# A change to a kernel

A Trainium2 kernel in Tile for eight cores. Each change is traced through the code before it is run; then its result is given, and at the end why.

## The inputs

From the reference program:

~~~python
D_MODEL = 2048
BATCH = 1
SEQ = 512
DEPTH = 1
CHUNK = 64
HEAD_DIM = 128
N_HEADS_SB = 8
N_HEADS_FOX = 8
W_SB = N_HEADS_SB * HEAD_DIM
W_FOX = N_HEADS_FOX * HEAD_DIM
MIX_WIDTH = W_SB + W_FOX
IN_COLS = 3 * W_SB + 3 * W_FOX + N_HEADS_FOX
D_FF = 4 * D_MODEL
Q_BLOCK = 128
EPS = 1e-6
kernel_name = "hybrid_stickbreaking_fox_block"
_drawn_inputs = setup_float32
def setup_float32(seed: int = 0) -> dict:
    key = jax.random.key(0)
    ks = jax.random.split(key, 12)
    f32 = jnp.float32
    x = jax.random.normal(ks[0], (BATCH, SEQ, D_MODEL), f32)
    g_attn = 1.0 + 0.05 * jax.random.normal(ks[1], (DEPTH, D_MODEL), f32)
    w_in = jax.random.normal(ks[2], (DEPTH, D_MODEL, IN_COLS), f32) * D_MODEL ** -0.5
    b_f = jax.random.uniform(ks[3], (DEPTH, N_HEADS_FOX), f32, 1.0, 4.0)
    g_out_sb = 1.0 + 0.05 * jax.random.normal(ks[4], (DEPTH, W_SB), f32)
    g_out_fox = 1.0 + 0.05 * jax.random.normal(ks[5], (DEPTH, W_FOX), f32)
    w_out = jax.random.normal(ks[6], (DEPTH, MIX_WIDTH, D_MODEL), f32) * MIX_WIDTH ** -0.5
    g_mlp = 1.0 + 0.05 * jax.random.normal(ks[7], (DEPTH, D_MODEL), f32)
    w_up = jax.random.normal(ks[8], (DEPTH, D_MODEL, D_FF), f32) * D_MODEL ** -0.5
    w_down = jax.random.normal(ks[9], (DEPTH, D_FF, D_MODEL), f32) * D_FF ** -0.5
    g_final = 1.0 + 0.05 * jax.random.normal(ks[10], (D_MODEL,), f32)
    return {"x": x, "g_attn": g_attn, "w_in": w_in, "b_f": b_f,
            "g_out_sb": g_out_sb, "g_out_fox": g_out_fox, "w_out": w_out,
            "g_mlp": g_mlp, "w_up": w_up, "w_down": w_down, "g_final": g_final}
def setup_float32(seed=0):
    import zlib
    import numpy as np
    out = dict(_drawn_inputs(seed))
    spreads = {}
    factors = {}
    for name, (base, spread) in spreads.items():
        noise = np.random.default_rng([zlib.crc32(name.encode()), seed]).standard_normal(out[name].shape)
        drawn = base * np.exp(spread * noise) if base else spread * noise
        out[name] = __import__('jax').numpy.asarray(drawn.astype(out[name].dtype))
    for name, factor in factors.items():
        out[name] = (out[name] * factor).astype(out[name].dtype)
    return out
def setup_inputs():
    return {k: jnp.asarray(v).astype(jnp.bfloat16) for k, v in setup_float32(0).items()}
~~~

## The kernel

This version passes the check below.

~~~python
import numpy as np
from concourse import mybir, bass
BF = mybir.dt.bfloat16
F32 = mybir.dt.float32
ACT = mybir.ActivationFunctionType
OP = mybir.AluOpType
AX = mybir.AxisListType
EPS = 1e-6
SCALE = 128 ** -0.5
BIG = -1.0e30
def input_shard_spec():
    a = ("core_a", "core_b", "hbm")
    return {"w_up": (None, None, a), "w_down": (None, a, None)}
def kernel(tc, ins, outs):
    nc = tc.nc
    x, w_in, w_out = ins["x"], ins["w_in"], ins["w_out"]
    w_up, w_down = ins["w_up"], ins["w_down"]
    out = outs[0]
    G8 = [list(range(8))]
    sp_pid = nc.sync.partition_id()
    tab = np.zeros((128, 16), np.float32)
    for p in range(128):
        tab[p, p % 16] = 1.0
    tab_d = nc.inline_tensor(tab)
    from contextlib import ExitStack
    es = ExitStack()
    with es:
        cp = es.enter_context(tc.sbuf_pool(name="cp", bufs=1))
        wp = es.enter_context(tc.sbuf_pool(name="wp", bufs=1))
        rp = es.enter_context(tc.sbuf_pool(name="rp", bufs=1))
        sp = es.enter_context(tc.sbuf_pool(name="sp", bufs=2))
        pp = es.enter_context(tc.psum_pool(name="pp", bufs=1))
        def ps(shape, dt=F32):
            return pp.tile(shape, dt, tag="mm", name="mm", bufs=2)
        def pz(shape, dt=F32):
            return pp.tile(shape, dt, tag="pz", name="pz", bufs=4)
        def pt_(shape, dt=F32):
            return pp.tile(shape, dt, tag="pt", name="pt", bufs=2)
        nc.scalar.preload_act_table_set("natural_log_exp_and_others")
        es.enter_context(tc.manual_schedule(engines={mybir.EngineType.PE, mybir.EngineType.DVE, mybir.EngineType.Activation, mybir.EngineType.SP}))
        early = tc.sbuf_pool(name="early", bufs=1)
        ep = early.__enter__()
        xr = cp.tile([128, 2048], BF, name="xr")
        nc.sync.dma_start(out=xr[0:64, :],
                          in_=x[0].rearrange("(b c t) d -> b c t d", b=4, c=8)[:, bass.ds(sp_pid, 1)]
                          .rearrange("b o t d -> b (o t) d"))
        xs0 = ep.tile([128, 16, 64], BF, name="xs0")
        def load_w(dst, col, n=128, parts=1, sel=None):
            st = 16 // parts
            for a in range(0, 16, st) if sel is None else (sel * st,):
                nc.sync.dma_start(
                    out=dst[:, a:a + st, :],
                    in_=w_in[0, a * 128:(a + st) * 128, bass.ds(sp_pid * n + col, n)]
                    .rearrange("(k p) c -> p k c", p=128))
        wq_s = ep.tile([128, 16, 128], BF, name="wq_s")
        wk_s = ep.tile([128, 16, 128], BF, name="wk_s")
        wq_f = ep.tile([128, 16, 128], BF, name="wq_f")
        wk_f = ep.tile([128, 16, 128], BF, name="wk_f")
        wvf = ep.tile([128, 16, 129], BF, name="wvf")
        wvs = ep.tile([128, 16, 128], BF, name="wvs")
        grow = cp.tile([50, 128], BF, name="grow")
        nc.scalar.dma_start(out=grow[0:16, :], in_=ins["g_attn"][0].rearrange("(k p) -> k p", p=128))
        nc.scalar.dma_start(out=grow[16:32, :], in_=ins["g_mlp"][0].rearrange("(k p) -> k p", p=128))
        nc.scalar.dma_start(out=grow[34:50, :], in_=ins["g_final"][:].rearrange("(k p) -> k p", p=128))
        load_w(wq_s[:], 0, parts=2)
        load_w(wk_s[:], 1024, parts=2, sel=0)
        tabs = cp.tile([128, 16], F32, name="tabs")
        bfr = cp.tile([128, 1], BF, name="bfr")
        wo = wp.tile([128, 2, 2048], BF, name="wo")
        wu = [wp.tile([128, 16, 256], BF, name=f"wu{c}") for c in range(4)]
        def loads_1():
            load_w(wk_s[:], 1024, parts=2, sel=1)
        def loads_2():
            load_w(wq_f[:], 3072)
            load_w(wvf[:, :, 0:128], 5120)
            nc.sync.dma_start(out=grow[32:33, :], in_=ins["g_out_sb"][0:1, bass.ds(sp_pid * 128, 128)])
            nc.sync.dma_start(out=grow[33:34, :], in_=ins["g_out_fox"][0:1, bass.ds(sp_pid * 128, 128)])
            load_w(wvf[:, :, 128:129], 6144, 1)
            nc.sync.dma_start(out=bfr[:], in_=ins["b_f"][0, bass.ds(sp_pid, 1)].partition_broadcast(128))
            load_w(wk_f[:], 4096)
            load_w(wvs[:], 2048)
            nc.sync.dma_start(out=tabs[:], in_=tab_d[:])
            nc.sync.dma_start(out=wo[:, 0, :], in_=w_out[0, bass.ds(sp_pid * 128, 128), :])
            nc.sync.dma_start(out=wo[:, 1, :], in_=w_out[0, bass.ds(sp_pid * 128 + 1024, 128), :])
            for c in range(4):
                nc.sync.dma_start(out=wu[c][:], in_=w_up[0, :, c * 256:(c + 1) * 256].rearrange("(k p) c -> p k c", p=128))
        wz = cp.tile([128, 512], BF, name="wz")
        nc.vector.memset(wz[:], 0.0)
        nc.vector.memset(xr[64:128, :], 0.0)
        g = nc.gpsimd
        ones = cp.tile([128, 128], BF, name="ones")
        g.memset(ones[:], 1.0)
        ident = cp.tile([128, 128], BF, name="ident")
        g.affine_select(out=ident[:], in_=ones[:], pattern=[[-1, 128]], compare_op=OP.is_equal,
                        fill=0.0, base=0, channel_multiplier=1)
        onesf = cp.tile([128, 128], F32, name="onesf")
        g.memset(onesf[:], 1.0)
        identf = cp.tile([128, 128], F32, name="identf")
        g.affine_select(out=identf[:], in_=onesf[:], pattern=[[-1, 128]], compare_op=OP.is_equal,
                        fill=0.0, base=0, channel_multiplier=1)
        epsb = cp.tile([128, 1], F32, name="epsb")
        g.memset(epsb[:], EPS)
        zer = cp.tile([128, 512], BF, name="zer")
        g.memset(zer[:], 0.0)
        nones = cp.tile([128, 128], BF, name="nones")
        g.memset(nones[:], -1.0)
        ntx = cp.tile([128, 128], BF, name="ntx")
        g.affine_select(out=ntx[:], in_=nones[:], pattern=[[1, 128]], compare_op=OP.is_ge,
                        fill=0.0, base=0, channel_multiplier=-1)
        mq = cp.tile([128, 128], BF, name="mq")
        g.affine_select(out=mq[:], in_=zer[:, 0:128], pattern=[[-1, 128]], compare_op=OP.is_ge,
                        fill=BIG, base=0, channel_multiplier=1)
        negm = cp.tile([128, 2, 256], BF, name="negm")
        g.affine_select(out=negm[:], in_=zer[:].rearrange("p (a b) -> p a b", a=2), pattern=[[-128, 2], [1, 256]],
                        compare_op=OP.is_gt, fill=BIG, base=0, channel_multiplier=-1)
        ntri = cp.tile([128, 128], BF, name="ntri")
        g.affine_select(out=ntri[:], in_=nones[:], pattern=[[-1, 128]], compare_op=OP.is_ge,
                        fill=0.0, base=0, channel_multiplier=1)
        rsel = cp.tile([128, 2, 128], BF, name="rsel")
        for b in range(2):
            g.memset(rsel[:, b, :], 0.0)
            for r in range(b, 4, 2):
                g.affine_select(out=rsel[:, b, :], in_=rsel[:, b, :], pattern=[[0, 128]], compare_op=OP.not_equal,
                                fill=1.0, base=-r, channel_multiplier=1)
        tmask = cp.tile([128, 16], F32, name="tmask")
        g.affine_select(out=tmask[:], in_=onesf[:, 0:16], pattern=[[-8, 16]], compare_op=OP.is_ge,
                        fill=0.0, base=0, channel_multiplier=1)
        g.affine_select(out=tmask[:], in_=tmask[:], pattern=[[8, 16]], compare_op=OP.is_ge,
                        fill=0.0, base=7, channel_multiplier=-1)
        bf32 = cp.tile([128, 1], F32, name="bf32")
        esel = cp.tile([128, 16], BF, name="esel")
        def warm(n, w=512):
            if n:
                p = pt_([128, 512])
                for _ in range(n):
                    nc.tensor.matmul(p[:, 0:w], lhsT=wz[:, 0:128], rhs=wz[:, 0:w], start=True, stop=True)
        warm(7)
        gT = cp.tile([128, 16], F32, name="gT")
        gp = pt_([128, 64], BF)
        nc.tensor.transpose(gp[:, 0:16], grow[0:16, :], ident[0:16, 0:16])
        nc.vector.tensor_copy(gT[:], gp[:, 0:16])
        hh = [rp.tile([128, 2, 8, 16, 16], BF, name=f"hh{h}") for h in range(2)]
        xrT = cp.tile([128, 16, 64], BF, name="xrT")
        def hview(pc):
            return hh[pc // 2][:, pc % 2].rearrange("p r a c -> p r (a c)")
        def hT(k, b0, b1):
            v = hview(k // 4).rearrange("p r (k b t) -> p k b r t", k=4, b=4)[:, k % 4]
            return v[:, b0] if b1 == b0 + 1 else v[:, b0:b1]
        hC = ep.tile([128, 16, 4, 128], BF, name="hC")
        def relayout(pc):
            nc.vector.tensor_copy(
                hC[:, pc * 4:pc * 4 + 4].rearrange("p k b (r t) -> p (k b) r t", r=8),
                hview(pc).rearrange("p r (kb t) -> p kb r t", t=16))
        def norm_x(cc):
            sq = ep.tile([128, 16, 64], BF, name="xsq")
            tmp = ep.tile([128, 16, 64], F32, name="xtmp")
            tp = []
            for a in range(4):
                p = pz([128, 8, 64])
                for k in range(8):
                    kk = (a % 2) * 8 + k
                    nc.tensor.matmul(p[:, k, :], lhsT=xr[:, kk * 128:(kk + 1) * 128], rhs=ident[:, 0:64],
                                     start=(k == 0), stop=True, skip_group_check=True)
                w = slice((a % 2) * 8, (a % 2) * 8 + 8)
                if a < 2:
                    nc.scalar.activation(sq[:, w, :], p[:], ACT.Square)
                else:
                    nc.vector.tensor_tensor(out=tmp[:, w, :], in0=p[:],
                                            in1=gT[:, w].unsqueeze(2).to_broadcast([128, 8, 64]), op=OP.mult)
                    tp.append(p)
            pss = pt_([128, 64])
            for k in range(16):
                nc.tensor.matmul(pss[:], lhsT=ones[:], rhs=sq[:, k, :], start=(k == 0), stop=(k == 15))
            rl = ep.tile([128, 64], F32, name="rl")
            nc.scalar.activation(rl[:], pss[:], ACT.Ln, bias=epsb[:], scale=1.0 / 2048)
            rb = ep.tile([128, 64], F32, name="rb")
            nc.scalar.activation(rb[:], rl[:], ACT.Exp, scale=-0.5)
            for pc in range(4):
                w = slice(pc * 4, pc * 4 + 4)
                nc.vector.tensor_tensor(out=xs0[:, w, :], in0=tmp[:, w, :],
                                        in1=rb[:].unsqueeze(1).to_broadcast([128, 4, 64]), op=OP.mult)
                inc = cc.remote_dma_broadcast_einops(hview(pc), xs0[:, w, :].rearrange("p k f -> p (k f)"),
                                                     remote_sem=cc.sems[8 + pc], repeat="R p f -> S p R f")
                cc.wait_inc(cc.sems[8 + pc], inc, acquire=[hview(pc)])
                if pc == 1:
                    nc.vector.tensor_copy(wk_s[0:1, 8, 0:1], xs0[0:1, 7, 0:1])
                    loads_1()
            nc.vector.tensor_copy(wq_f[0:1, 0, 0:1], xs0[0:1, 15, 0:1])
            loads_2()
            for a in range(2):
                nc.scalar.activation(xrT[:, a * 8:(a + 1) * 8, :], tp[a][:], ACT.Copy)
        gT2 = cp.tile([128, 34], F32, name="gT2")
        def gains2():
            gp2 = pt_([128, 64], BF)
            nc.tensor.transpose(gp2[:, 0:50], grow[:, :], ident[0:50, 0:50])
            nc.vector.tensor_copy(gT2[:], gp2[:, 16:50])
        qs = cp.tile([128, 512], BF, name="qs")
        ks = cp.tile([128, 512], BF, name="ks")
        qf = cp.tile([128, 512], BF, name="qf")
        kf = cp.tile([128, 512], BF, name="kf")
        vs = [cp.tile([128, 128], BF, name=f"vs{i}") for i in range(4)]
        vf = [cp.tile([128, 128], BF, name=f"vf{i}") for i in range(4)]
        fl = [cp.tile([128, 2], F32, name=f"fl{h}") for h in range(2)]
        def qkv_pair():
            pq, pk = ps([128, 512]), ps([128, 512])
            for pc in range(4):
                for p, w in ((pq, wq_s), (pk, wk_s)):
                    for k in range(pc * 4, pc * 4 + 4):
                        nc.tensor.matmul(p[:], lhsT=w[:, k, :], rhs=hT(k, 0, 4), start=(k == 0), stop=(k == 15))
                relayout(pc)
            nc.vector.tensor_scalar(out=qs[:], in0=pq[:], scalar1=SCALE, scalar2=None, op0=OP.mult)
            nc.scalar.activation(ks[:], pk[:], ACT.Copy)
        def qkv_t(dst, w, h, sc, act=False):
            p = ps([128, 256])
            for k in range(16):
                nc.tensor.matmul(p[:], lhsT=w[:, k, :], rhs=hT(k, 2 * h, 2 * h + 2), start=(k == 0), stop=(k == 15))
            o = dst[:, h * 256:(h + 1) * 256]
            if sc:
                nc.vector.tensor_scalar(out=o, in0=p[:], scalar1=SCALE, scalar2=None, op0=OP.mult)
            elif act:
                nc.scalar.activation(o, p[:], ACT.Copy)
            else:
                nc.vector.tensor_copy(o, p[:])
        def qkv_v(i, fox_side):
            h, b = i // 2, i % 2
            n = 129 if fox_side else 128
            w = wvf if fox_side else wvs
            p = ps([128, n])
            for k in range(16):
                nc.tensor.matmul(p[:], lhsT=hC[:, k, i, :], rhs=w[:, k, :], start=(k == 0), stop=(k == 15))
            if fox_side:
                nc.scalar.activation(fl[h][:, b:b + 1], p[:, 128:129], ACT.Identity, bias=bf32[:])
                nc.scalar.activation(vf[i][:], p[:, 0:128], ACT.Copy)
            else:
                nc.vector.tensor_copy(vs[i][:], p[:])
        lfs = []
        crow = [cp.tile([128, 128], BF, name=f"crow{h}") for h in range(2)]
        chls = [cp.tile([128, 128], BF, name=f"chl{h}") for h in range(2)]
        for h in range(2):
            g.memset(chls[h][:], 0.0)
        def gates(h):
            ab = sp.tile([128, 2], F32, tag="g_ab", name="g_ab")
            nc.scalar.activation(ab[:], fl[h][:], ACT.Abs)
            e = sp.tile([128, 2], F32, tag="g_e", name="g_e")
            nc.scalar.activation(e[:], ab[:], ACT.Exp, scale=-1.0)
            l = sp.tile([128, 2], F32, tag="g_l", name="g_l")
            nc.scalar.activation(l[:], e[:], ACT.Ln, bias=1.0)
            yield
            lf = sp.tile([128, 2], F32, tag="g_lf", name="g_lf")
            nc.vector.scalar_tensor_tensor(out=lf[:], in0=fl[h][:], scalar=0.0, in1=l[:], op0=OP.min, op1=OP.subtract)
            hib = cp.tile([128, 2], BF, name=f"lfh{h}")
            nc.vector.tensor_copy(hib[:], lf[:])
            lob = cp.tile([128, 2], BF, name=f"lfl{h}")
            nc.vector.tensor_tensor(out=lob[:], in0=lf[:], in1=hib[:], op=OP.subtract)
            lfs.append((hib, lob))
            yield
            cps = pt_([128, 2])
            for b in range(2):
                i = 2 * h + b
                for j in range(i + 1):
                    for t in range(2):
                        nc.tensor.matmul(cps[:, b:b + 1], lhsT=(ntx if j == i else nones)[:],
                                         rhs=lfs[j // 2][t][:, j % 2:j % 2 + 1], start=(b == 0 and j == 0 and t == 0),
                                         stop=True, skip_group_check=True)
            chl = chls[h]
            nc.vector.tensor_copy(chl[:, 0:2], cps[:])
            nc.vector.tensor_tensor(out=chl[:, 2:4], in0=cps[:], in1=chl[:, 0:2], op=OP.subtract)
            yield
            tp = pt_([128, 128], BF)
            nc.tensor.transpose(tp[:], chl[:], ident[:])
            nc.vector.tensor_copy(crow[h][:], tp[:])
        mixT = cp.tile([128, 4, 2, 128], BF, name="mixT")
        def head_out(h, head, o, rs):
            ss = sp.tile([128, 2], F32, tag="hss", name="hss", bufs=3)
            for b in range(2):
                junk = sp.tile([128, 128], BF, tag="hj", name="hj")
                nc.scalar.activation(junk[:], o[:, b, :], ACT.Square, accum_out=ss[:, b:b + 1],
                                     **({} if rs is None else {"scale": rs[:, b:b + 1]}))
            lnv = sp.tile([128, 2], F32, tag="hln", name="hln", bufs=3)
            nc.scalar.activation(lnv[:], ss[:], ACT.Ln, bias=epsb[:], scale=1.0 / 128)
            r = sp.tile([128, 2], F32, tag="hr", name="hr", bufs=3)
            nc.scalar.activation(r[:], lnv[:], ACT.Exp, scale=-0.5)
            yield
            on = sp.tile([128, 2, 128], BF, tag="on", name="on", bufs=3)
            for b in range(2):
                if rs is None:
                    nc.vector.tensor_scalar(out=on[:, b, :], in0=o[:, b, :], scalar1=r[:, b:b + 1], scalar2=None,
                                            op0=OP.mult)
                else:
                    nc.vector.tensor_scalar(out=on[:, b, :], in0=o[:, b, :], scalar1=r[:, b:b + 1],
                                            scalar2=rs[:, b:b + 1], op0=OP.mult, op1=OP.mult)
            yield
            tp = pt_([128, 2, 128], BF)
            for b in range(2):
                nc.tensor.transpose(tp[:, b, :], on[:, b, :], ident[:])
            nc.vector.tensor_scalar(out=mixT[:, 2 * h:2 * h + 2, head, :], in0=tp[:],
                                    scalar1=gT2[:, 16 + head:17 + head], scalar2=None, op0=OP.mult)
        def sb(h):
            n2 = h + 1
            q = qs[:, h * 256:(h + 1) * 256]
            zp, hi, lo, abt = {}, {}, {}, {}
            for jp in reversed(range(n2)):
                z = pz([128, 2, 256])
                for jj in range(2):
                    j = 2 * jp + jj
                    w = slice(128 if j == 2 * h + 1 else 0, 256)
                    nc.tensor.matmul(z[:, jj, w], lhsT=ks[:, j * 128:(j + 1) * 128], rhs=q[:, w], start=(jj == 0),
                                     stop=True, skip_group_check=True)
                if jp == h:
                    nc.tensor.matmul(z[:, 0, 0:128], lhsT=ident[:], rhs=negm[:, 0, 0:128], start=False, stop=True,
                                     skip_group_check=True)
                    nc.tensor.matmul(z[:, 1, :], lhsT=ident[:], rhs=negm[:, 1, :], start=False, stop=True,
                                     skip_group_check=True)
                zp[jp] = z
            def chain(jp):
                ab = sp.tile([128, 2, 256], F32, tag="ab", name="ab")
                nc.scalar.activation(ab[:], zp[jp][:], ACT.Abs)
                nc.scalar.activation(ab[:], ab[:], ACT.Exp, scale=-1.0)
                nc.scalar.activation(ab[:], ab[:], ACT.Ln, bias=1.0)
                abt[jp] = ab
            def split(jp):
                s = sp.tile([128, 2, 256], F32, tag="spl", name="spl")
                nc.vector.scalar_tensor_tensor(out=s[:], in0=zp[jp][:], scalar=0.0, in1=abt[jp][:], op0=OP.max, op1=OP.add)
                th = sp.tile([128, 2, 256], BF, tag="sphi", name="sphi", bufs=3)
                nc.vector.tensor_copy(th[:], s[:])
                tl = sp.tile([128, 2, 256], BF, tag="splo", name="splo", bufs=3)
                nc.vector.tensor_tensor(out=tl[:], in0=s[:], in1=th[:], op=OP.subtract)
                hi[jp] = th
                lo[jp] = tl
            chain(h)
            yield
            if h:
                chain(0)
                yield
            split(h)
            yield
            aT = {}
            for jp in reversed(range(n2)):
                if jp < h:
                    split(jp)
                    yield
                z = zp[jp]
                for jj in range(2):
                    j = 2 * jp + jj
                    seq = [(jq, t) for jq in range(j, 2 * n2) for t in ((hi, lo) if jq == j else (hi,))]
                    for jq, t in seq:
                        w = slice(128 if jq == 2 * h + 1 else 0, 256)
                        nc.tensor.matmul(z[:, jj, w], lhsT=(ntri[:] if jq == j else nones[:]),
                                         rhs=t[jq // 2][:, jq % 2, w], start=False, stop=True,
                                         skip_group_check=True)
                a = sp.tile([128, 2, 256], BF, tag="aT", name="aT", bufs=3)
                nc.scalar.activation(a[:], z[:], ACT.Exp)
                aT[jp] = a
                if jp:
                    yield
            yield
            o = pt_([128, 2, 128])
            for b in range(2):
                i = 2 * h + b
                for j in range(i + 1):
                    nc.tensor.matmul(o[:, b, :], lhsT=aT[j // 2][:, j % 2, b * 128:(b + 1) * 128], rhs=vs[j][:],
                                     start=(b == 0 and j == 0), stop=True, skip_group_check=True)
            yield from head_out(h, 0, o, None)
        def fox(h):
            nm = sp.tile([128, 2], F32, tag="nm", name="nm")
            p = sp.tile([128, 2, 512], BF, tag="pf", name="pf")
            s = sp.tile([128, 2], F32, tag="psm", name="psm")
            zs = []
            z = None
            for b in range(2):
                i = 2 * h + b
                nk = (i + 1) * 128
                if b == 0 or h:
                    z = pz([128, 512])
                    off = 0
                else:
                    off = 128
                first = off == 0
                zz = z[:, off:off + nk]
                nc.tensor.matmul(zz, lhsT=qf[:, i * 128:(i + 1) * 128], rhs=kf[:, 0:nk], start=first, stop=True,
                                 skip_group_check=True)
                for j in range(i + 1):
                    nc.tensor.matmul(zz[:, j * 128:(j + 1) * 128], lhsT=rsel[:, j % 2, :], rhs=crow[j // 2][:],
                                     start=False, stop=True, skip_group_check=True)
                nc.tensor.matmul(zz[:, i * 128:nk], lhsT=ident[:], rhs=mq[:], start=False, stop=True,
                                 skip_group_check=True)
                zs.append(zz)
            for b in range(2):
                nc.vector.tensor_reduce(out=nm[:, b:b + 1], in_=zs[b], axis=AX.X, op=OP.max, negate=True)
            yield
            for b in range(2):
                nk = (2 * h + b + 1) * 128
                nc.scalar.activation(p[:, b, 0:nk], zs[b], ACT.Exp, bias=nm[:, b:b + 1], accum_out=s[:, b:b + 1])
            yield
            n = 4 * h + 3
            tp = (pz if h else pt_)([128, n, 128], BF)
            idx = [(b, j) for b in range(2) for j in range(2 * h + b + 1)]
            for m, (b, j) in enumerate(idx):
                nc.tensor.transpose(tp[:, m, :], p[:, b, j * 128:(j + 1) * 128], ident[:])
            pT = sp.tile([128, 7, 128], BF, tag="pT", name="pT")
            nc.vector.tensor_copy(pT[:, 0:n, :], tp[:])
            rs = sp.tile([128, 2], F32, tag="prs", name="prs")
            nc.vector.reciprocal(rs[:], s[:])
            yield
            o = (pz if h else pt_)([128, 2, 128])
            for m, (b, j) in enumerate(idx):
                nc.tensor.matmul(o[:, b, :], lhsT=pT[:, m, :], rhs=vf[j][:], start=(m == 0), stop=True,
                                 skip_group_check=True)
            yield from head_out(h, 1, o, rs)
        def fin_gen(gn):
            for _ in gn:
                pass
        rcv = [rp.tile([128, 2048], BF, name=f"rcv{b}") for b in range(4)]
        wT = [cp.tile([128, 16, 16], F32, name=f"wT{b}") for b in range(4)]
        ev2 = [cp.tile([128, 1], F32, name=f"ev2_{b}") for b in range(4)]
        def a2a(cc, sem, dst, src):
            inc = cc.remote_dma_broadcast_einops(dst[:], src[:], remote_sem=sem, rearrange="R (S t) f -> S (R t) f")
            cc.wait_inc(sem, inc, acquire=[dst[:]])
        def outproj(i, hook=None, act=(0, 2)):
            pt = sp.tile([128, 2048], BF, tag="part", name="part", bufs=2)
            for c in range(4):
                p = (ps, pz)[c % 2]([128, 512])
                for hd in range(2):
                    nc.tensor.matmul(p[:], lhsT=mixT[:, i, hd, :], rhs=wo[:, hd, c * 512:(c + 1) * 512],
                                     start=(hd == 0), stop=(hd == 1))
                if c in act:
                    nc.scalar.activation(pt[:, c * 512:(c + 1) * 512], p[:], ACT.Copy)
                else:
                    nc.vector.tensor_copy(pt[:, c * 512:(c + 1) * 512], p[:])
                if hook is not None and c in hook:
                    hook[c]()
            return pt
        def send(cc, i, pt):
            a2a(cc, cc.sems[i], rcv[i], pt)
        w3 = []
        def colsum(sq):
            part = sp.tile([128, 16], F32, tag="cs", name="cs")
            nc.vector.tensor_reduce(out=part[:], in_=sq[:].rearrange("p k t -> p t k"), axis=AX.X, op=OP.add)
            return part
        def pick(gs):
            jk = sp.tile([128, 16], F32, tag="pj", name="pj")
            t = sp.tile([128, 1], F32, tag="pk", name="pk")
            nc.vector.tensor_tensor_reduce(out=jk[:], in0=gs, in1=tmask[:], scale=1.0, scalar=0.0, op0=OP.mult,
                                           op1=OP.add, accum_out=t[:])
            return t
        def bk(t):
            return t.unsqueeze(1).to_broadcast([128, 16, 16])
        def bt(t):
            return t.unsqueeze(2).to_broadcast([128, 16, 16])
        def mid(cc, i):
            h, b = i // 2, i % 2
            y = pz([128, 16, 16])
            if i == 1:
                for k in range(16):
                    nc.tensor.matmul(y[:, k, :], lhsT=xr[:, k * 128:(k + 1) * 128], rhs=ident[:, i * 16:(i + 1) * 16],
                                     start=(k == 0), stop=True, skip_group_check=True)
                yield
            for k in range(16):
                nc.tensor.matmul(y[:, k, :], lhsT=rcv[i][:, k * 128:(k + 1) * 128], rhs=esel[:],
                                 start=(k == 0 and i != 1), stop=True, skip_group_check=True)
            x1 = y if i == 1 else wT[i]
            if i != 1:
                nc.vector.tensor_tensor(out=wT[i][:], in0=y[:], in1=xrT[:, :, i * 16:(i + 1) * 16], op=OP.add)
            xs = sp.tile([128, 16, 16], BF, tag="xs", name="xs")
            nc.vector.tensor_tensor(out=xs[:], in0=x1[:], in1=bt(gT2[:, 0:16]), op=OP.mult)
            inc = cc.remote_dma_broadcast_einops(hh[h][:, b].rearrange("p r k t -> p r (k t)"),
                                                 xs[:].rearrange("p k t -> p (k t)"),
                                                 remote_sem=cc.sems[4 + i], repeat="R p f -> S p R f")
            cc.wait_inc(cc.sems[4 + i], inc, acquire=[hh[h][:, b].rearrange("p r k t -> p r (k t)")])
            sq = sp.tile([128, 16, 16], F32, tag="sqf", name="sqf")
            nc.scalar.activation(sq[:], x1[:], ACT.Square)
            yield
            cs = colsum(sq)
            yield
            gs = pt_([128, 16])
            nc.tensor.matmul(gs[:], lhsT=onesf[:], rhs=cs[:], start=True, stop=True)
            v = sp.tile([128, 16], F32, tag="v2", name="v2")
            nc.vector.tensor_scalar(out=v[:], in0=gs[:], scalar1=1.0 / 2048, scalar2=EPS, op0=OP.mult, op1=OP.add)
            nc.vector.tensor_tensor(out=wT[i][:], in0=x1[:], in1=bk(v[:]), op=OP.mult)
            vp = pick(v[:])
            nc.vector.scalar_tensor_tensor(out=ev2[i][:], in0=vp[:], scalar=EPS, in1=vp[:], op0=OP.mult, op1=OP.mult)
            if i == 3:
                for t in range(2):
                    w3.append(lp.tile([128, 16, 16], BF, name=f"w3_{t}"))
                nc.vector.tensor_copy(w3[0][:], wT[3][:])
                nc.vector.tensor_tensor(out=w3[1][:], in0=wT[3][:], in1=w3[0][:], op=OP.subtract)
        def up(h, u):
            for f in range(8):
                p = ps([128, 256])
                for k in range(16):
                    nc.tensor.matmul(p[:], lhsT=wu[f // 2][:, k, (f % 2) * 128:(f % 2 + 1) * 128],
                                     rhs=hh[h][:, :, :, k, :], start=(k == 0), stop=(k == 15))
                r = sp.tile([128, 256], BF, tag="ur", name="ur", bufs=3)
                nc.scalar.activation(r[:], p[:], ACT.Relu)
                t = lp.tile([128, 256], BF, tag="u", name="u", bufs=12)
                nc.vector.tensor_tensor(out=t[:], in0=r[:], in1=r[:], op=OP.mult)
                u.append(t)
                yield
        def down(cc, i, u, rcv2):
            b = i % 2
            pt = sp.tile([128, 2048], BF, tag="part", name="part", bufs=2)
            for c in range(4):
                p = ps([128, 512])
                for f in range(8):
                    nc.tensor.matmul(p[:], lhsT=u[f][:, b * 128:(b + 1) * 128], rhs=wd[c][:, f, :],
                                     start=(f == 0), stop=(f == 7))
                if c % 2 == 0:
                    nc.scalar.activation(pt[:, c * 512:(c + 1) * 512], p[:], ACT.Copy)
                else:
                    nc.vector.tensor_copy(pt[:, c * 512:(c + 1) * 512], p[:])
            a2a(cc, cc.sems[i], rcv2[i], pt)
        def down_last(cc, i, u, rcv2, hook):
            b = i % 2
            pt = sp.tile([128, 2048], BF, tag="part", name="part", bufs=2)
            def a2a_part(lo, hi, sem):
                inc = cc.remote_dma_broadcast_einops(rcv2[i][:, lo:hi], pt[:, lo:hi], remote_sem=sem,
                                                     rearrange="R (S t) f -> S (R t) f")
                cc.wait_inc(sem, inc, acquire=[rcv2[i][:, lo:hi]])
            for c in range(8):
                p = ps([128, 256])
                w = slice(c * 256, (c + 1) * 256)
                for f in range(8):
                    nc.tensor.matmul(p[:], lhsT=u[f][:, b * 128:(b + 1) * 128],
                                     rhs=wd[c // 2][:, f, (c % 2) * 256:(c % 2 + 1) * 256],
                                     start=(f == 0), stop=(f == 7))
                    if f == 3 and c + 0.5 in hook:
                        hook[c + 0.5]()
                if c % 2:
                    nc.scalar.activation(pt[:, w], p[:], ACT.Copy)
                else:
                    nc.vector.tensor_copy(pt[:, w], p[:])
                if c == 5:
                    a2a_part(0, 1536, cc.sems[8])
                if c == 7:
                    a2a_part(1536, 2048, cc.sems[i])
                if c in hook:
                    hook[c]()
        def out_dma(eng, i, fin, a=0, b=128):
            eng.dma_start(
                out=out[0, i * 128:(i + 1) * 128, :].rearrange("(r t) (c d) -> t c r d", r=8, c=8)[a // 8:b // 8],
                in_=fin[i][a:b])
        def final(cc, i, rcv2, fin, ks=((0, 16),)):
            single = len(ks) == 1
            sq = sp.tile([128, 16, 16], F32, tag="sqf", name="sqf")
            sg = lp.tile([128, 2, 16, 8], BF, tag="sg", name="sg", bufs=2)
            sgv = sg[:].rearrange("p a t c -> p c a t")
            ys = [pz([128, k1 - k0, 16]) for k0, k1 in ks]
            if single:
                src = [lp.tile([128, 16, 16], F32, tag="xo", name="xo", bufs=2)]
            else:
                src = ys
                for (k0, k1), y in zip(ks, ys):
                    for t in range(2):
                        nc.tensor.matmul(y[:], lhsT=ident[:], rhs=w3[t][:, k0:k1], start=(t == 0), stop=True,
                                         skip_group_check=True)
                yield
            gs = None if single else pt_([128, 16])
            if not single:
                sqb = lp.tile([128, 16, 16], BF, tag="sqb", name="sqb", bufs=1)
            for n, (k0, k1) in enumerate(ks):
                y = ys[n]
                for k in range(k0, k1):
                    nc.tensor.matmul(y[:, k - k0, :], lhsT=rcv2[i][:, k * 128:(k + 1) * 128], rhs=esel[:],
                                     start=(k == 0 and single), stop=True, skip_group_check=True)
                w = slice(k0, k1)
                if single:
                    nc.vector.tensor_tensor(out=src[0][:], in0=y[:], in1=wT[i][:], op=OP.add)
                    nc.scalar.activation(sq[:], src[0][:], ACT.Square)
                else:
                    nc.scalar.activation(sqb[:, w], y[:], ACT.Square)
                    if n == 0:
                        out_dma(nc.scalar, 2, fin)
                nc.vector.tensor_tensor(out=sgv[:, k0 // 2:k1 // 2], in0=src[n][:].rearrange("p (c a) t -> p c a t", a=2),
                                        in1=gT2[:, 18 + k0:18 + k1].rearrange("p (c a) -> p c a", a=2).unsqueeze(3)
                                        .to_broadcast([128, (k1 - k0) // 2, 2, 16]), op=OP.mult)
                if k1 < 16:
                    yield
            if not single:
                for k in range(16):
                    nc.tensor.matmul(gs[:], lhsT=ones[:], rhs=sqb[:, k, :],
                                     start=(k == 0), stop=(k == 15))
            else:
                cs = colsum(sq)
                yield
                gs = pt_([128, 16])
                nc.tensor.matmul(gs[:], lhsT=onesf[:], rhs=cs[:], start=True, stop=True)
            ms = pick(gs[:])
            lnv = sp.tile([128, 1], F32, tag="lnv", name="lnv", bufs=4)
            nc.scalar.activation(lnv[:], ms[:], ACT.Ln, bias=ev2[i][:], scale=1.0 / 2048)
            r = sp.tile([128, 1], F32, tag="rstd", name="rstd", bufs=4)
            nc.scalar.activation(r[:], lnv[:], ACT.Exp, scale=-0.5)
            tp = pt_([128, 2, 128], BF)
            for a in range(2):
                nc.tensor.transpose(tp[:, a, :], sg[:, a, :, :].rearrange("p t c -> p (t c)"), ident[:])
            fo = sp.tile([128, 2, 128], BF, tag="fo", name="fo")
            nc.vector.tensor_scalar(out=fo[:], in0=tp[:], scalar1=r[:], scalar2=None, op0=OP.mult)
            yield
            pieces = ((0, 128),) if single else ((0, 64), (64, 128))
            for n, (a, b) in enumerate(pieces):
                sem = cc.sems[4 + i] if n == 0 else cc.sems[9]
                inc = cc.remote_dma_broadcast_einops(fin[i][a:b], fo[a:b].rearrange("p a d -> p (a d)"),
                                                     remote_sem=sem, repeat="R p f -> S p R f")
                cc.wait_inc(sem, inc, acquire=[fin[i][a:b]])
                if i != 2:
                    out_dma(nc.sync, i, fin, a, b)
        with tc.collective(replica_groups=G8, shared_outs=[t[:] for t in rcv] + [t[:] for t in hh], sems=12) as cc:
            norm_x(cc)
            ga, gb = gates(0), gates(1)
            s0, s1 = sb(0), sb(1)
            f0, f1 = fox(0), fox(1)
            m0, m1, m2, m3 = [mid(cc, i) for i in range(4)]
            warm(6)
            qkv_pair()
            next(s0)
            next(s1)
            qkv_t(qf, wq_f, 0, 1)
            next(s0)
            qkv_t(qf, wq_f, 1, 1)
            nc.scalar.copy(bf32[:], bfr[:])
            next(s1)
            qkv_v(0, 1)
            qkv_v(1, 1)
            next(ga)
            next(s1)
            next(ga)
            next(s0)
            qkv_t(kf, wk_f, 0, 0, True)
            next(ga)
            next(s1)
            fin_gen(ga)
            qkv_v(2, 1)
            next(f0)
            next(s1)
            qkv_v(3, 1)
            next(gb)
            next(f0)
            next(gb)
            qkv_v(0, 0)
            next(f0)
            next(gb)
            qkv_v(1, 0)
            fin_gen(gb)
            next(s0)
            next(f0)
            next(s1)
            next(s0)
            next(f0)
            qkv_t(kf, wk_f, 1, 0, True)
            gains2()
            fin_gen(s0)
            fin_gen(f0)
            next(f1)
            nc.scalar.copy(esel[:], tabs[:])
            qkv_v(2, 0)
            p0 = outproj(0, {1: lambda: next(f1)})
            send(cc, 0, p0)
            next(f1)
            qkv_v(3, 0)
            next(s1)
            next(f1)
            p1 = outproj(1, {1: lambda: next(s1), 2: lambda: next(f1)}, (0, 2, 3))
            send(cc, 1, p1)
            fin_gen(s1)
            fin_gen(f1)
            next(m0)
            p2 = outproj(2, {1: lambda: (next(m1), next(m1))})
            send(cc, 2, p2)
            next(m0)
            p3 = outproj(3)
            send(cc, 3, p3)
            next(m1)
            early.__exit__(None, None, None)
            lp = es.enter_context(tc.sbuf_pool(name="lp", bufs=1))
            wd = [lp.tile([128, 8, 512], BF, name=f"wd{c}") for c in range(4)]
            fin = [lp.tile([128, 8, 256], BF, name=f"fin{b}") for b in range(4)]
            u0 = []
            g0 = up(0, u0)
            next(g0)
            fin_gen(m0)
            fin_gen(m1)
            next(m2)
            next(g0)
            next(m2)
            next(m3)
            next(g0)
            fin_gen(m2)
            next(m3)
            for c in range(4):
                nc.vector.tensor_copy(wd[c][0:1, 0, 0:1], ident[0:1, 0:1])
            for c in range(4):
                nc.sync.dma_start(out=wd[c][:], in_=w_down[0, :, c * 512:(c + 1) * 512].rearrange("(k p) c -> p k c", p=128))
            next(g0)
            fin_gen(m3)
            fin_gen(g0)
        rcv2 = rcv
        with tc.collective(replica_groups=G8, shared_outs=[t[:] for t in rcv2] + [t[:] for t in fin], sems=10) as cc:
            down(cc, 0, u0, rcv2)
            down(cc, 1, u0, rcv2)
            u1 = []
            g1 = up(1, u1)
            e0, e1, e2 = [final(cc, i, rcv2, fin) for i in range(3)]
            e3 = final(cc, 3, rcv2, fin, ((0, 12), (12, 16)))
            next(g1)
            next(e0)
            next(g1)
            next(e0)
            next(e1)
            next(g1)
            fin_gen(e0)
            next(e1)
            next(g1)
            fin_gen(e1)
            fin_gen(g1)
            down(cc, 2, u1, rcv2)
            down_last(cc, 3, u1, rcv2, {2: lambda: next(e2), 4.5: lambda: next(e2), 4: lambda: fin_gen(e2)})
            next(e3)
            next(e3)
            next(e3)
            fin_gen(e3)
~~~

## The check

Each version is built for the chip and then run in the instruction-level simulator with its race detector on. The run must end, and the outputs must be finite and agree with the reference within bounds. A version can fail by a data race, a semaphore race, a deadlock, NaN or inf, wrong values, a read of memory that it has not written, or a refusal by the build. The simulator fills memory that was never written with NaN and refuses most reads of bytes that still belong to an earlier tile. Tile gives a tile its slot at its first write; tiles of one tag take their slots in the order in which the code first writes them, while other ready work may be reordered; a deadlock over slots is found when the kernel is built. The race detector takes semaphore waits and drains, with what follows from them, as order. Queue order serves between TensorE's matmuls and transposes, except in the row-tile case below; on another engine it does not order a compute instruction's write after an earlier compute instruction's read, whatever the distance. It also counts as data races, when nothing orders them, two engines on one PSUM bank and 32-partition quadrant, reads included; two matmuls from different row tiles of one tiling mode into one bank and quadrant; and two Pool instructions in which different Q7 cores both read or both write the same 16 partitions, the cores being counted from each operand's start partition. A wait on an engine's compute instruction covers its earlier compute instructions. Most reads of SBUF or PSUM bytes last written under another tensor's name are refused, padding included.

## Change 1, to the kernel above

~~~diff
--- before.py
+++ after.py
@@ -270,30 +270,32 @@
             nc.tensor.transpose(tp[:], chl[:], ident[:])
             nc.vector.tensor_copy(crow[h][:], tp[:])
         mixT = cp.tile([128, 4, 2, 128], BF, name="mixT")
-        def head_out(h, head, o, rs):
-            ss = sp.tile([128, 2], F32, tag="hss", name="hss", bufs=3)
-            for b in range(2):
+        def head_out(h, head, o, rs, bs=(0, 1)):
+            n = len(bs)
+            ss = sp.tile([128, n], F32, tag="hss", name="hss", bufs=4)
+            for m, b in enumerate(bs):
                 junk = sp.tile([128, 128], BF, tag="hj", name="hj")
-                nc.scalar.activation(junk[:], o[:, b, :], ACT.Square, accum_out=ss[:, b:b + 1],
+                nc.scalar.activation(junk[:], o[:, m, :], ACT.Square, accum_out=ss[:, m:m + 1],
                                      **({} if rs is None else {"scale": rs[:, b:b + 1]}))
-            lnv = sp.tile([128, 2], F32, tag="hln", name="hln", bufs=3)
+            lnv = sp.tile([128, n], F32, tag="hln", name="hln", bufs=4)
             nc.scalar.activation(lnv[:], ss[:], ACT.Ln, bias=epsb[:], scale=1.0 / 128)
-            r = sp.tile([128, 2], F32, tag="hr", name="hr", bufs=3)
+            r = sp.tile([128, n], F32, tag="hr", name="hr", bufs=4)
             nc.scalar.activation(r[:], lnv[:], ACT.Exp, scale=-0.5)
             yield
-            on = sp.tile([128, 2, 128], BF, tag="on", name="on", bufs=3)
-            for b in range(2):
+            on = sp.tile([128, n, 128], BF, tag="on", name="on", bufs=4)
+            for m, b in enumerate(bs):
                 if rs is None:
-                    nc.vector.tensor_scalar(out=on[:, b, :], in0=o[:, b, :], scalar1=r[:, b:b + 1], scalar2=None,
+                    nc.vector.tensor_scalar(out=on[:, m, :], in0=o[:, m, :], scalar1=r[:, m:m + 1], scalar2=None,
                                             op0=OP.mult)
                 else:
-                    nc.vector.tensor_scalar(out=on[:, b, :], in0=o[:, b, :], scalar1=r[:, b:b + 1],
+                    nc.vector.tensor_scalar(out=on[:, m, :], in0=o[:, m, :], scalar1=r[:, m:m + 1],
                                             scalar2=rs[:, b:b + 1], op0=OP.mult, op1=OP.mult)
             yield
-            tp = pt_([128, 2, 128], BF)
-            for b in range(2):
-                nc.tensor.transpose(tp[:, b, :], on[:, b, :], ident[:])
-            nc.vector.tensor_scalar(out=mixT[:, 2 * h:2 * h + 2, head, :], in0=tp[:],
+            tp = pt_([128, n, 128], BF)
+            for m in range(n):
+                nc.tensor.transpose(tp[:, m, :], on[:, m, :], ident[:])
+            i0 = 2 * h + bs[0]
+            nc.vector.tensor_scalar(out=mixT[:, i0:i0 + n, head, :], in0=tp[:],
                                     scalar1=gT2[:, 16 + head:17 + head], scalar2=None, op0=OP.mult)
         def sb(h):
             n2 = h + 1
@@ -354,13 +356,17 @@
                 if jp:
                     yield
             yield
-            o = pt_([128, 2, 128])
-            for b in range(2):
-                i = 2 * h + b
-                for j in range(i + 1):
-                    nc.tensor.matmul(o[:, b, :], lhsT=aT[j // 2][:, j % 2, b * 128:(b + 1) * 128], rhs=vs[j][:],
-                                     start=(b == 0 and j == 0), stop=True, skip_group_check=True)
-            yield from head_out(h, 0, o, None)
+            groups = ((0,), (1,)) if h else ((0, 1),)
+            for bs in groups:
+                o = pt_([128, len(bs), 128])
+                for m, b in enumerate(bs):
+                    i = 2 * h + b
+                    for j in range(i + 1):
+                        nc.tensor.matmul(o[:, m, :], lhsT=aT[j // 2][:, j % 2, b * 128:(b + 1) * 128], rhs=vs[j][:],
+                                         start=(m == 0 and j == 0), stop=True, skip_group_check=True)
+                yield from head_out(h, 0, o, None, bs)
+                if bs == (0,):
+                    yield
         def fox(h):
             nm = sp.tile([128, 2], F32, tag="nm", name="nm")
             p = sp.tile([128, 2, 512], BF, tag="pf", name="pf")
@@ -402,11 +408,18 @@
             rs = sp.tile([128, 2], F32, tag="prs", name="prs")
             nc.vector.reciprocal(rs[:], s[:])
             yield
-            o = (pz if h else pt_)([128, 2, 128])
-            for m, (b, j) in enumerate(idx):
-                nc.tensor.matmul(o[:, b, :], lhsT=pT[:, m, :], rhs=vf[j][:], start=(m == 0), stop=True,
-                                 skip_group_check=True)
-            yield from head_out(h, 1, o, rs)
+            groups = ((0,), (1,)) if h else ((0, 1),)
+            for bs in groups:
+                o = (pz if h else pt_)([128, len(bs), 128])
+                first = True
+                for m, (b, j) in enumerate(idx):
+                    if b in bs:
+                        nc.tensor.matmul(o[:, b - bs[0], :], lhsT=pT[:, m, :], rhs=vf[j][:], start=first, stop=True,
+                                         skip_group_check=True)
+                        first = False
+                yield from head_out(h, 1, o, rs, bs)
+                if bs == (0,):
+                    yield
         def fin_gen(gn):
             for _ in gn:
                 pass
@@ -630,41 +643,47 @@
             fin_gen(ga)
             qkv_v(2, 1)
             next(f0)
-            next(s1)
+            next(f0)
             qkv_v(3, 1)
+            next(s1)
             next(gb)
-            next(f0)
             next(gb)
             qkv_v(0, 0)
             next(f0)
             next(gb)
             qkv_v(1, 0)
             fin_gen(gb)
+            next(f0)
             next(s0)
+            gains2()
+            qkv_t(kf, wk_f, 1, 0, True)
             next(f0)
-            next(s1)
             next(s0)
-            next(f0)
-            qkv_t(kf, wk_f, 1, 0, True)
-            gains2()
+            fin_gen(f0)
             fin_gen(s0)
-            fin_gen(f0)
             next(f1)
+            next(s1)
             nc.scalar.copy(esel[:], tabs[:])
-            qkv_v(2, 0)
             p0 = outproj(0, {1: lambda: next(f1)})
             send(cc, 0, p0)
+            qkv_v(2, 0)
             next(f1)
-            qkv_v(3, 0)
             next(s1)
             next(f1)
             p1 = outproj(1, {1: lambda: next(s1), 2: lambda: next(f1)}, (0, 2, 3))
             send(cc, 1, p1)
+            qkv_v(3, 0)
+            next(s1)
+            next(f1)
+            next(s1)
+            next(f1)
+            next(m0)
+            p2 = outproj(2, {1: lambda: (next(s1), next(f1))})
+            send(cc, 2, p2)
             fin_gen(s1)
             fin_gen(f1)
-            next(m0)
-            p2 = outproj(2, {1: lambda: (next(m1), next(m1))})
-            send(cc, 2, p2)
+            next(m1)
+            next(m1)
             next(m0)
             p3 = outproj(3)
             send(cc, 3, p3)
~~~

### Trace

1. Hunks in order.
 - `head_out` gains `bs`. Tags `hss`, `hln`, `hr`, `on` go from `bufs=3` to 4, and shapes become `[128, n]` and `[128, n, 128]`. `o`, `ss` and `r` are indexed by `m`, while `rs` is still indexed by `b`. The `mixT` slice becomes `i0:i0 + n`.
 - `sb`: the output stage is split into one PSUM `pt` tile per group when `h` is 1, with an extra `yield` after group `(0,)`.
 - `fox`: the same split, with `o` from `pz` when `h` is 1 and from `pt` when `h` is 0.
 - Main sequence: `next` calls on s0, s1, f0, f1, m0 and m1 are reordered. `gains2()` and `qkv_t(kf, wk_f, 1, 0, True)` move up, `qkv_v(2, 0)` and `qkv_v(3, 0)` move down, and the hook of `outproj(2)` changes.

2. `head_out` operands. For `bs=(1,)`, n = 1 and m = 0. `o[:, 0, :]` has shape [128,128], `ss[:, 0:1]` takes the sum, and the scale is `rs[:, 1:2]`, written whole by `nc.vector.reciprocal(rs[:], s[:])`. With h = 1, `i0` = 3 and the target is `mixT[:, 3:4, head, :]`, shape [128,1,128], against `tp` [128,1,128]. For `bs=(0, 1)`, `i0` = 2h and n = 2, as before the change. VectorE and ScalarE each read one PSUM tensor and write SBUF, which the Trainium skill's PSUM page allows. Shapes and operands hold.

3. Accumulation starts. In `sb`, `start=(m == 0 and j == 0)` is true once per tile. In `fox`, `first` is True on the first matmul of each group, then False. For h = 1, `idx` has 3 entries with b = 0 and 4 with b = 1, and `pT[:, m, :]` keeps the global m. Each group has its own tile and bank, so no `first_mm` clears another group's bits. The sums are right.

4. Is `mixT` index 2 written before `outproj(2)` reads it? The steps of s1 end at: chain(1) [1], chain(0) [2], split(1) [3], aT[1] [4], split(0) [5], aT[0] [6], group 0 `o` and ScalarE work [7], `on` [8], transpose and `mixT` [9], group 1 `o` [10], `on` [11], end. Calls: [1] to [4] lie in kept lines, [5] after `qkv_v(3, 1)`, [6] after the first `next(f1)`, [7] after `qkv_v(2, 0)`, [8] in the hook of `outproj(1)`, [9] and [10] after `qkv_v(3, 0)`, [11] in the hook of `outproj(2)`. So [7] finds `vs[2]` written, [10] finds `vs[3]` written, and index 2 is written at [9].
 For f1: [1] scores, [2] exp in the hook of `outproj(0)`, [3] `pT`, [4] group 0, [5] `on` in `outproj(1)`, [6] `mixT` index 2, [7] group 1, [8] in `outproj(2)`. Index 3 of both heads is written by `fin_gen(s1)` and `fin_gen(f1)` before `outproj(3)`. Nothing is read early.

5. Could the remote write into `hh` by `mid(cc, 0)` meet a core still reading `hh`? The last `hT` read is `qkv_t(kf, wk_f, 1, 0, True)`, still ahead of `outproj(0)` on TensorE. The moved `qkv_v` calls read `hC`, a local copy. `mid(cc, 0)` needs `rcv[0]` from every core, and each core's send depends on VectorE and ScalarE copies of matmuls that follow those reads. The chain covers it. `early.__exit__` also remains after the last `hC` and `wvs` reader.

6. The `pz` tag, 4 slots. At f1[1], two score tiles join s1's `zp[0]`: three live. s1[6] frees `zp[0]`. In `outproj(0)`, c = 1 makes three until its copy, then the hook f1[2] frees two. f1[7] holds one `o` across `next(m0)`, whose `y` is consumed at once, and across c = 1 of `outproj(2)`, so two are live. After that `mid(cc, 1)` holds its `y` to its end, with slots to spare. No pressure here.

7. The `pt` tag, 2 slots, followed through the moved `gains2()`.
 f0 with h = 0 has these steps: scores and max [1], exp [2], transposes and `pT` [3], `o` plus ScalarE statistics [4], `on` [5], end. The new calls are two after `qkv_v(2, 1)` ([1], [2]), one after `qkv_v(0, 0)` ([3]), and one after `fin_gen(gb)` ([4]).
 s0 steps: chain [1], split [2], aT [3], `o` plus statistics [4], `on` [5]. Three calls lie in unchanged lines, after `qkv_pair()`, after the first `qkv_t(qf, ...)` and after the second `next(ga)`. The call after the new `next(f0)` is therefore [4].
 f0[4] takes `o = (pz if h else pt_)(...)`, which is `pt_` for h = 0: one `pt` slot. s0[4] takes `o = pt_([128, len(bs), 128])`: the second slot.

8. Are both `o` tiles still live at `gains2()`? The read of `o` in step [4] is only the ScalarE Square. The other read is the VectorE `tensor_scalar` into `on`, in `head_out` after its first `yield`, which is step [5] of each generator. The new text runs `next(f0)` [4], `next(s0)` [4], `gains2()`, `qkv_t(kf, ...)`, `next(f0)` [5], `next(s0)` [5]. Both `o` tiles therefore await a VectorE read that is written later.

9. What does `gains2()` need? `gp2 = pt_([128, 64], BF)` is a third `pt` tile, first written by `nc.tensor.transpose(gp2[:, 0:50], ...)`. That write needs a slot, so it needs f0[5] or s0[5] on VectorE. The next line, `nc.vector.tensor_copy(gT2[:], gp2[:, 16:50])`, waits for that transpose and stands ahead of both `on` writes in VectorE's text order. `tc.manual_schedule` names PE, DVE, Activation and SP, so these engines keep the written order. The cycle is: transpose waits for a slot, the slot waits for `on`, `on` stands behind the gT2 copy, and the copy waits for the transpose.

10. Can anything else free a slot? The `pt` tiles of `gb` end inside `fin_gen(gb)`, and f0's `tp` ended at [3], so the two slots hold exactly the two `o` tiles. Before the change, `gains2()` followed s0[5] and f0[5], when both tiles had had their last reads. Only the new position makes three live. Later `pt` use holds at most s1's `o` plus one `tp`, which fits.

11. Weighing. Shapes, accumulation, `mixT` order, remote writes and `pz` slots hold. The `pt` tag is asked for a third tile with both slots held by tiles whose last VectorE readers come after the copy that needs the third. With the order fixed, this holds on every core and the build should find it. The forecast is a deadlock over slots; the remaining doubt is whether the scheduler could still move `on` ahead of the copy.

Verdict before the run: it deadlocks (chance of passing: 6 in 100).

### Result

The version deadlocked.

~~~text
concourse.bass_interp.DeadlockException: Deadlock detected!
Tile pt_714 (needed by I-715, InstMatmult from kernel.py::195) is waiting for a slot of tag 'pt' (without tag= or offset=, a tile's tag is its name) of pool 'pp' (bufs=2); all of that tag's slots are held by pt_688, pt_701.
If the tiles on a line above must be live at the same time, raise bufs= for their tag or give some of them another tag.
Core 0, ins I-716, InstTensorCopy from kernel.py::196 deadlocked waiting for instruction I-715, InstMatmult from kernel.py::195 to complete in instruction I-716
Core 0, ins I-718, InstMatmult from kernel.py::216 deadlocked waiting for instruction I-715, InstMatmult from kernel.py::195 to start in instruction I-718
Core 0, ins I-719, InstMatmult from kernel.py::216 deadlocked waiting for instruction I-718, InstMatmult from kernel.py::216 to start in instruction I-719
Core 0, ins I-720, InstMatmult from kernel.py::216 deadlocked waiting for instruction I-719, InstMatmult from kernel.py::216 to start in instruction I-720
Core 0, ins I-726, InstMatmult from kernel.py::216 deadlocked waiting for instruction I-725, InstMatmult from kernels/tile
~~~

## Trying a fix

Step 9 found it: pt_714 is gp2 of gains2(), I-715 its transpose, I-716 the gT2 copy; pt_688 and pt_701 are the o tiles of f0 and s0. The repair can run gains2() while a slot is free; before f0 takes o it also stays early, as intended.

~~~diff
--- before.py
+++ after.py
@@ -654,7 +654,7 @@
             qkv_v(1, 0)
             fin_gen(gb)
+            gains2()
             next(f0)
             next(s0)
-            gains2()
             qkv_t(kf, wk_f, 1, 0, True)
             next(f0)
~~~

After fin_gen(gb) every earlier pt tile has its last read written, so gp2 gets a slot and the gT2 copy frees it at once. The two o tiles then fill both slots, and both on writes come before fin_gen(f0) asks for tp. The grow loads and ident come earlier. Later, s1 holds at most one pt tile beside a short one, and pz peaks at three or four. The remaining risk is a fault in the reordered m0, m1 or send lines. Chance of passing: 88 in 100.

The patched version passed the check.

The pass confirms that the version builds, ends and agrees with the reference once `gains2()` stands ahead of both fourth calls; it was not run on a chip. The patch cures the fault for the check. It gives up only the place of `gains2()` behind those calls; the call still precedes `qkv_t(kf, wk_f, 1, 0, True)`, as the change intended. The forecast's doubt about the m0, m1 and send lines found no fault. No other place needs mending.

## Why change 1 failed

The rule is that a tile takes its slot at its first write, so under a fixed order, when every slot of the tag is held, the last use of at least one holder must not stand behind an instruction that waits, directly or through another, for the new tile's slot. The first half is stated in the check above, and the two slots of `pt` come from `bufs=2` in the code. Before the change, `gains2()` followed the fifth calls of s0 and f0, so both `on` writes already stood ahead of its copy into `gT2`.

On a chip. The build stops while the instructions are being ordered, so no program exists and nothing reaches a chip.

The trace in hindsight. Steps 7 to 10 decided it. Recounted, they hold, except that step 10 is loose in one place: the `cps` tile of `gb` had its last read in the third `next(gb)`, and only its `tp` ends inside `fin_gen(gb)`, which leaves the count of held slots unchanged. Step 9's claim that the engines named in `tc.manual_schedule` "keep the written order" rested on the call's name, as no printed line defines it; the result fits it and answers the doubt in step 11 about moving `on` ahead. The findings on `mixT`, `pz` and `hh` are supported by the patched version, which keeps those lines and passed; no second fault showed.

To carry over. When a call that takes a PSUM tile is moved among paused generators under a manual schedule, list the tiles of that tag still awaiting a read at the new place and compare them with `bufs`. Check too whether the reads that free them stand later on an engine that must first serve the moved call.
